# A change to a kernel

A Trainium2 kernel in Tile for eight cores. Each change is traced through the code before it is run; then its result is given, and at the end why.

## The inputs

From the reference program:

~~~python
D_MODEL = 1024
BATCH = 1
SEQ = 512
DEPTH = 1
N_MEM = 256
XATTN_HEADS = 4
XATTN_HEAD_DIM = D_MODEL // XATTN_HEADS
D_FF = 2816
GLA_HEADS = 4
GLA_DK = 64
GLA_DV = 128
GLA_KEY_W = GLA_HEADS * GLA_DK
GLA_VAL_W = GLA_HEADS * GLA_DV
GATE_RANK = 16
GATE_TAU = 16.0
CHUNK = 64
CONV_W = 512
CONV_K = 3
D_MIX = GLA_VAL_W + CONV_W
EPS = 1e-6
IN_SPLITS = (GLA_KEY_W, GLA_KEY_W, GLA_VAL_W, GLA_VAL_W, GATE_RANK, GATE_RANK,
             CONV_W, CONV_W, CONV_W)
D_IN = sum(IN_SPLITS)
kernel_name = "hybrid_gla_shortconv_macaron_memxattn"
_drawn_inputs = setup_float32
def setup_float32(seed: int = 0) -> dict:
    key = jax.random.key(0)
    ks = iter(jax.random.split(key, 40))
    def dense(shape, fan_in):
        return jax.random.normal(next(ks), shape, jnp.float32) * (fan_in ** -0.5)
    def gain(shape):
        return 1.0 + 0.02 * jax.random.normal(next(ks), shape, jnp.float32)
    def small(shape, scale=0.02, offset=0.0):
        return offset + scale * jax.random.normal(next(ks), shape, jnp.float32)
    L = DEPTH
    return {
        "x": jax.random.normal(next(ks), (BATCH, SEQ, D_MODEL), jnp.float32),
        "mem": jax.random.normal(next(ks), (BATCH, N_MEM, D_MODEL), jnp.float32),
        "ffn1_norm": gain((L, D_MODEL)),
        "ffn1_w_gate": dense((L, D_MODEL, D_FF), D_MODEL),
        "ffn1_w_up": dense((L, D_MODEL, D_FF), D_MODEL),
        "ffn1_w_down": dense((L, D_FF, D_MODEL), D_FF),
        "mix_norm": gain((L, D_MODEL)),
        "w_in": dense((L, D_MODEL, D_IN), D_MODEL),
        "gate_fwd_w": dense((L, GATE_RANK, GLA_KEY_W), GATE_RANK),
        "gate_fwd_b": small((L, GLA_KEY_W), 0.5, 1.0),
        "gate_bwd_w": dense((L, GATE_RANK, GLA_KEY_W), GATE_RANK),
        "gate_bwd_b": small((L, GLA_KEY_W), 0.5, 1.0),
        "gla_norm": gain((L, GLA_VAL_W)),
        "conv_w": dense((L, CONV_K, CONV_W), CONV_K),
        "conv_b": small((L, CONV_W)),
        "w_out": dense((L, D_MIX, D_MODEL), D_MIX),
        "xattn_norm": gain((L, D_MODEL)),
        "mem_norm": gain((L, D_MODEL)),
        "xattn_w_q": dense((L, D_MODEL, D_MODEL), D_MODEL),
        "xattn_w_kv": dense((L, D_MODEL, 2 * D_MODEL), D_MODEL),
        "xattn_w_o": dense((L, D_MODEL, D_MODEL), D_MODEL),
        "ffn2_norm": gain((L, D_MODEL)),
        "ffn2_w_gate": dense((L, D_MODEL, D_FF), D_MODEL),
        "ffn2_w_up": dense((L, D_MODEL, D_FF), D_MODEL),
        "ffn2_w_down": dense((L, D_FF, D_MODEL), D_FF),
        "final_norm": gain((D_MODEL,)),
    }
def setup_float32(seed=0):
    import zlib
    import numpy as np
    out = dict(_drawn_inputs(seed))
    spreads = {}
    factors = {'ffn1_norm': 4.826,
     'gate_bwd_w': 2.696,
     'gla_norm': 8.0,
     'conv_b': 5.562,
     'xattn_norm': 8.0,
     'mem_norm': 8.0,
     'ffn2_norm': 8.0,
     'final_norm': 2.805}
    for name, (base, spread) in spreads.items():
        noise = np.random.default_rng([zlib.crc32(name.encode()), seed]).standard_normal(out[name].shape)
        drawn = base * np.exp(spread * noise) if base else spread * noise
        out[name] = __import__('jax').numpy.asarray(drawn.astype(out[name].dtype))
    for name, factor in factors.items():
        out[name] = (out[name] * factor).astype(out[name].dtype)
    return out
def setup_inputs():
    return {k: jnp.asarray(v).astype(jnp.bfloat16) for k, v in setup_float32(0).items()}
~~~

## The kernel

This version passes the check below. Lines that stand in the diff are not repeated here, as marked.

~~~python
import concourse.bass as bass
import concourse.masks as masks
from concourse import mybir
BF = mybir.dt.bfloat16
F32 = mybir.dt.float32
HF = mybir.dt.float16
AF = mybir.ActivationFunctionType
OP = mybir.AluOpType
GROUP = [list(range(8))]
EPS = 1e-6
XS = 1.0 / 16
NB, BT = 2, 256
FT = [(0, 128), (128, 128), (256, 96)]
def input_shard_spec():
    a = ("core_a", "core_b", "hbm")
    h = ("core_a", "core_b")
    return {
        "ffn1_w_gate": (None, None, a), "ffn1_w_up": (None, None, a), "ffn1_w_down": (None, None, a),
        "ffn2_w_gate": (None, None, a), "ffn2_w_up": (None, None, a), "ffn2_w_down": (None, None, a),
        "mix_norm": (None, a), "xattn_norm": (None, a), "ffn2_norm": (None, a), "final_norm": (a,),
        "gate_fwd_w": (None, None, h), "gate_bwd_w": (None, None, h),
        "gate_fwd_b": (None, h), "gate_bwd_b": (None, h),
        "gla_norm": (None, a), "conv_w": (None, None, a), "conv_b": (None, a),
        "w_out": (None, None, a), "xattn_w_q": (None, None, h), "xattn_w_o": (None, None, a),
    }
def kernel(tc, ins, outs):
    nc = tc.nc
    ET = mybir.EngineType
    with (
        tc.sbuf_pool(name="w", bufs=1) as wp,
        tc.sbuf_pool(name="t", bufs=2) as tp,
        tc.psum_pool(name="pa", bufs=6) as pa,
        tc.psum_pool(name="pb", bufs=2) as pb,
    ):
        with tc.manual_schedule(engines={ET.PE, ET.DVE, ET.Activation, ET.Pool, ET.SP}):
            _body(tc, nc, ins, outs, wp, tp, pa, pb)
def _body(tc, nc, ins, outs, wp, tp, pa, pb):
    V, S, P, G, Q = nc.vector, nc.scalar, nc.tensor, nc.gpsimd, nc.sync
    mm = P.matmul
    def W(shape, dt, name, tag=None, bufs=None):
        return wp.tile(shape, dt, name=name, tag=tag or name, bufs=bufs)
    def PA(name="pa"):
        return pa.tile([128, 512], F32, name=name, tag="pa")
    def PB(name="pb"):
        return pb.tile([128, 512], F32, name=name, tag="pb")
    def PBh(name="pbh"):
        return pb.tile([128, 1024], HF, name=name, tag="pb")
    def PBb(name="pbb"):
        return pb.tile([128, 1024], BF, name=name, tag="pb")
    warm = W([128, 256], BF, "warm")
    V.memset(warm[:], 0.0)
    identb = W([128, 128], BF, "identb")
# ... lines 53 to 76 stand in the diff
    Q.dma_start(out=rows[8:16, :], in_=ins["mem_norm"][0].rearrange("(k p) -> k p", p=128))
    for i, nm in ((16, "mix_norm"), (17, "xattn_norm"), (18, "ffn2_norm")):
        Q.dma_start(out=rows[i:i + 1, :], in_=ins[nm][:, :])
    Q.dma_start(out=rows[19:20, :], in_=ins["final_norm"].rearrange("(a b) -> a b", a=1))
    ld_dn(0)
    Q.dma_start(out=rows[20:21, 0:64], in_=ins["gate_fwd_b"][:, :])
    Q.dma_start(out=rows[20:21, 64:128], in_=ins["gate_bwd_b"][:, :])
    Q.dma_start(out=rows[21:22, 0:64], in_=ins["gla_norm"][:, :])
    Q.dma_start(out=rows[21:22, 64:128], in_=ins["conv_b"][:, :])
    Q.dma_start(out=rows[22:25, 64:128], in_=ins["conv_w"][0])
    wg2 = W([32, 2, 128], BF, "wg2")
    G.memset(wg2[:], 0.0)
    Q.dma_start(out=wg2[0:16, 0, 0:64], in_=ins["gate_fwd_w"][0])
    Q.dma_start(out=wg2[16:32, 1, 64:128], in_=ins["gate_bwd_w"][0])
    wi = W([128, 8, 544], BF, "wi")
    win = ins["w_in"][0].rearrange("(k p) n -> p k n", p=128)
    def ld(dst, off, n):
        Q.dma_start(out=wi[:, :, dst:dst + n], in_=win[:, :, bass.ds(off, n)])
    ld(384, 1536, 32)
    ld(256, 256 + hd * 64, 64)
    ld(320, 1568 + pid * 64, 64)
    ld(128, hd * 64, 64)
    ld(192, 2592 + pid * 64, 64)
    ld(416, 512 + pid * 64, 64)
    ld(480, 576 + hd * 256 - pid * 64, 64)
# ... lines 102 to 120 stand in the diff
    ones = W([128, 128], BF, "ones")
    V.memset(ones[:], 1.0)
    onesf = W([128, 128], F32, "onesf")
    V.memset(onesf[:], 1.0)
    eps = W([128, 1], F32, "eps")
    V.memset(eps[:], EPS)
    epsx = W([128, 1], F32, "epsx")
    V.memset(epsx[:], EPS * XS * XS)
    leig = W([128, 1], F32, "leig")
    V.memset(leig[:], -2.0794415416798357)
    identf = W([128, 128], F32, "identf")
    V.tensor_copy(identf[:], identb[:])
    ident = W([128, 128], HF, "ident")
    V.tensor_copy(ident[:], identb[:])
    carry = W([128, BT], F32, "carry")
    G.memset(carry[:], 1.0)
    G.memset(carry[:].rearrange("p (c t) -> p c t", t=64)[:, :, 0:1], 0.0)
    msk = W([128, 2, 128], BF, "msk")
    G.memset(msk[:], 1.0)
    G.affine_select(out=msk[:, 0, :], in_=msk[:, 0, :], compare_op=OP.is_ge, fill=0.0, base=0,
                    pattern=[[1, 128]], channel_multiplier=-1)
    G.affine_select(out=msk[:, 1, :], in_=msk[:, 1, :], compare_op=OP.is_ge, fill=0.0, base=0,
                    pattern=[[-1, 128]], channel_multiplier=1)
    G.memset(msk[0:64, 0, 64:128], 0.0)
    G.memset(msk[64:128, 1, 0:64], 0.0)
    g8 = W([128, 8], F32, "g8")
    gc = W([128, 32], F32, "gc")
    g8m = W([128, 8], F32, "g8m")
    ghalf = W([128, 4], F32, "ghalf")
    gx = W([128, 4], F32, "gx")
    def columns_first():
        ps = PBb()
        P.transpose(ps[:, 0:8], rows[0:8, :], identb[0:8, 0:8])
        V.tensor_scalar(out=g8[:], in0=ps[:, 0:8], scalar1=XS, scalar2=None, op0=OP.mult)
    def columns_rest():
        ps = PBb()
        P.transpose(ps[:, 0:32], rows[:, :], identb[0:32, 0:32])
        V.tensor_copy(gc[:], ps[:, 0:32])
        V.tensor_scalar(out=ghalf[:], in0=gc[:, 16:20], scalar1=8.0 * XS, scalar2=None, op0=OP.mult)
        V.tensor_scalar(out=gx[:], in0=gc[:, 16:20], scalar1=XS, scalar2=None, op0=OP.mult)
        V.tensor_scalar(out=g8m[:], in0=gc[:, 8:16], scalar1=XS, scalar2=None, op0=OP.mult)
# ... lines 162 to 168 stand in the diff
    xT = [W([128, 8, BT], HF, f"xT{b}") for b in range(NB)]
    memT = W([128, 8, 256], HF, "memT")
    xres = [[W([128, BT], F32, f"xres{s}{b}", f"xres{b}", 2) for b in range(NB)] for s in range(4)]
# ... lines 172 to 183 stand in the diff
    def rstd16(key, ss):
        l = tp.tile([128, 2], F32, name="ssl")
        S.activation(out=l[:], in_=ss[:], func=AF.Ln, scale=XS * XS / 1024, bias=epsx[:])
        c = W([128, 2], F32, f"col{key}")
        S.activation(out=c[:], in_=l[:], func=AF.Exp, scale=-0.5)
        col[key] = c
        return c
    def col_to_rows(key):
        c = col[key]
        dg = tp.tile([128, 2, 128], F32, name="dg")
        for t in range(2):
            V.tensor_scalar(out=dg[:, t, :], in0=identf[:], scalar1=c[:, t:t + 1], scalar2=None, op0=OP.mult)
        ps = PB("bcx")
        mm(ps[:, 0:BT], onesf[:], dg[:].rearrange("p a b -> p (a b)"), start=True, stop=True)
        bc[key] = W([128, BT], F32, f"bc{key}")
        S.copy(bc[key][:], ps[:, 0:BT])
    def residual(b):
        ps = PBb("res")
        for t in range(2):
            P.transpose(ps[:, t * 128:(t + 1) * 128], xn[:, 2 * b + t, bass.ds(pidp * 128, 128)], identb[:])
        V.tensor_copy(xres[0][b][:], ps[:, 0:BT])
        S.activation(out=xg[0][b][:], in_=xres[0][b][:], func=AF.Copy, scale=gx[:, 0:1])
    with tc.collective(
        replica_groups=GROUP, sems=32,
        shared_outs=flat(actg) + [t[:] for t in mixg] + flat(every[0:2]) + flat(ev8[0:2]),
    ) as cc:
        nsem = [0]
        def send(dst, src, repeat):
            sem = cc.sems[nsem[0]]
            nsem[0] += 1
            inc = cc.remote_dma_broadcast_einops(dst, src, remote_sem=sem, repeat=repeat)
            cc.wait_inc(sem, inc, acquire=[dst])
# ... lines 216 to 222 stand in the diff
            V.tensor_tensor(out=gs[:m], in0=pg[:m, 0:BT], in1=r[:m, :], op=OP.mult)
            sil = tp.tile([128, BT], HF, name="sil")
            S.activation(out=sil[:m], in_=gs[:m], func=AF.Silu)
# ... lines 226 to 233 stand in the diff
                gu_act(b, f, pg, pu, r)
        def down(i, b):
# ... lines 236 to 242 stand in the diff
            y = ps[:, 0:BT]
            if r is not None:
                t = tp.tile([128, BT], F32, name="ybc")
                V.tensor_tensor(out=t[:], in0=y, in1=r[:], op=OP.mult)
                y = t[:]
            g = ghalf[:, s:s + 1] if half else gx[:, s:s + 1]
            xnew = xres[s + 1][b] if s < 3 else tp.tile([128, BT], F32, name="xlast")
            pay = tp.tile([128, BT], HF, name="pay")
            def do_xnew():
                V.scalar_tensor_tensor(out=xnew[:], in0=y, scalar=0.5 / XS if half else 1.0, in1=xres[s][b][:], op0=OP.mult, op1=OP.add)
            do_xnew()
            sq = tp.tile([128, BT], BF, name="sq")
            S.activation(out=sq[:], in_=xnew[:], func=AF.Square)
            xgo = tp.tile([128, BT], HF, name="xgo") if s == 3 else pay
            V.scalar_tensor_tensor(out=xgo[:], in0=y, scalar=g, in1=xg[s][b][:], op0=OP.mult, op1=OP.add)
            pq = PB("ssq")
            if s == 3:
                pt = PBh()
                for t in range(2):
                    P.transpose(pt[:, t * 128:(t + 1) * 128], xgo[:, t * 128:(t + 1) * 128], ident[:])
# ... lines 263 to 276 stand in the diff
            S.activation(out=r[:], in_=l[:], func=AF.Exp, scale=-0.5)
            return r
# ... lines 279 to 285 stand in the diff
            S.activation(out=c[:], in_=l[:], func=AF.Exp, scale=-0.5)
            return c
        sall = W([128, 8, 128], BF, "sall")
        G.memset(sall[0:64, 0, :], 0.0)
        G.memset(sall[64:128, 7, :], 0.0)
        qf = W([128, 512], BF, "qf")
        qb = W([128, 512], BF, "qb")
        G.memset(qf[64:128, :], 0.0)
        G.memset(qb[0:64, :], 0.0)
# ... lines 295 to 302 stand in the diff
        bgs = W([128, 512], HF, "bgs")
# ... lines 304 to 310 stand in the diff
            for k in range(8):
# ... lines 312 to 320 stand in the diff
            d = mx_[b]
            d["pk"] = PA("pk")
            proj(d["pk"], b, 256, 128)
        def mix_gate(b):
            d = mx_[b]
            pG = PB("pG")
            mm(pG[:, 0:BT], wg2[:, 0, :], d["zT"][:], start=True, stop=False)
            mm(pG[:, 0:BT], wg2[:, 1, :], d["zT"][:, ::-1], start=False, stop=True)
            gb = gc[:, 20:21]
            e1 = tp.tile([128, BT], F32, name="e1")
            S.activation(out=e1[:], in_=pG[:, 0:BT], func=AF.Abs, bias=gb)
            S.activation(out=e1[:], in_=e1[:], func=AF.Exp, scale=-1.0)
            S.activation(out=e1[:], in_=e1[:], func=AF.Ln, bias=1.0)
# ... lines 334 to 341 stand in the diff
            cch = cum[:].rearrange("p (c t) -> p c t", t=64)
            S.activation(out=dec[0:64, 4 * b:4 * b + 4], in_=cch[0:64, :, 63], func=AF.Exp, scale=1.0 / 16)
            S.activation(out=dec[64:128, 4 * b:4 * b + 4], in_=cch[64:128, ::-1, 63], func=AF.Exp, scale=1.0 / 16)
            S.activation(out=ep[:], in_=cum[:], func=AF.Exp, scale=1.0 / 16, bias=leig[:])
        def mix_kin(b):
            d = mx_[b]
            cols = slice(b * BT, b * BT + BT)
            pk, em = d["pk"], d["em"]
            V.tensor_tensor(out=kin[0:64, cols], in0=pk[0:64, 0:BT], in1=em[0:64, :], op=OP.mult)
            V.tensor_tensor(out=kin[64:128, cols], in0=pk[0:64, 0:BT], in1=em[64:128, ::-1], op=OP.mult)
            kst = d["kst"] = tp.tile([128, 4, 64], BF, name="kst")
            V.tensor_tensor(out=kst[:], in0=kin[:, cols].rearrange("p (c t) -> p c t", t=64),
                            in1=dec[:, 4 * b:4 * b + 4].unsqueeze(2).to_broadcast([128, 4, 64]), op=OP.mult)
        def mix_q(b):
            d = mx_[b]
            pq = PA("pq")
            proj(pq, b, 128, 128)
            d["pqn"] = tp.tile([128, BT], HF, name="pqn")
            V.tensor_tensor(out=d["pqn"][:], in0=pq[:, 0:BT], in1=d["bc"][:], op=OP.mult)
        def mix_qin(b):
            d = mx_[b]
            cols = slice(b * BT, b * BT + BT)
            V.tensor_tensor(out=qf[0:64, cols], in0=d["pqn"][0:64, :], in1=d["ep"][0:64, :], op=OP.mult)
# ... lines 365 to 371 stand in the diff
                    mm(pv[:, t * 128:(t + 1) * 128], every[0][b][:, k, t * 128:(t + 1) * 128], wi[:, k, 416:544], start=k == 0, stop=k == 7)
# ... lines 373 to 393 stand in the diff
            pat = PA("pat")
            for e, qx in ((0, qf), (1, qb)):
                for t in range(2):
                    sl = slice(b * BT + t * 128, b * BT + (t + 1) * 128)
                    mm(pat[:, (2 * t + e) * 128:(2 * t + e + 1) * 128], kin[:, sl], qx[:, sl], start=True, stop=True)
            for t in range(2):
                V.scalar_tensor_tensor(out=attm[:, :, 2 * b + t, :], in0=pat[:, t * 256:(t + 1) * 256].rearrange("p (e c) -> p e c", e=2),
                                       scalar=d["col"][:, t:t + 1], in1=msk[:], op0=OP.mult, op1=OP.mult)
        def mix_r(b):
            d = mx_[b]
            c0 = b * BT
            cols = slice(c0, c0 + BT)
            pr = PA("pr")
            proj(pr, b, 0, 128)
            V.tensor_tensor(out=bgs[64:128, cols], in0=d["pk"][64:128, 0:BT], in1=d["bc"][64:128, :], op=OP.mult)
# ... lines 409 to 435 stand in the diff
            for t in range(2):
                n = 2 * b + t
                o = po[:, t * 128:(t + 1) * 128]
                mm(o, vt[:, n, :], attm[:, 0, n, :], start=True, stop=False)
                mm(o, vt[:, n, :], attm[:, 1, n, :], start=False, stop=False)
                for e in range(2):
                    ch = 2 * n + e
                    oc = po[:, t * 128 + e * 64:t * 128 + (e + 1) * 64]
                    sl = slice(ch * 64, (ch + 1) * 64)
                    mm(oc, sall[:, ch, :], qf[:, sl], start=False, stop=False)
                    mm(oc, sall[:, ch, :], qb[:, sl], start=False, stop=e == 1)
        def mix_norm(b):
            d = mx_[b]
            c0 = b * BT
            po = d["po"]
            sq = tp.tile([128, BT], BF, name="sqo")
            S.activation(out=sq[:], in_=po[:, 0:BT], func=AF.Square)
            pn = PB("pn")
            mm(pn[:, 0:BT], ones[:], sq[:], start=True, stop=True)
            a1 = tp.tile([64, BT], F32, name="a1")
            V.scalar_tensor_tensor(out=a1[:], in0=po[0:64, 0:BT], scalar=gc[0:64, 21:22], in1=rsl[0:64, c0:c0 + BT], op0=OP.mult, op1=OP.mult)
            l = tp.tile([128, BT], F32, name="rl")
            S.activation(out=l[0:64, :], in_=pn[0:64, 0:BT], func=AF.Ln, scale=1.0 / 128, bias=eps[0:64, :])
            S.activation(out=l[0:64, :], in_=l[0:64, :], func=AF.Exp, scale=-0.5)
            V.tensor_tensor(out=mix[0:64, c0:c0 + BT], in0=a1[:], in1=l[0:64, :], op=OP.mult)
            send(mixg[b][:], mix[:, c0:c0 + BT], "R p f -> S p R f")
        def mix_out(b):
            ps = PA("pw")
            for R in range(8):
                mm(ps[:, 0:BT], wout[:, R, :], mixg[b][:, R, :], start=R == 0, stop=R == 7)
# ... lines 466 to 474 stand in the diff
                row_sums(memn, t, ss)
            rstd16("m", ss)
        def mem_kv(c):
            ps = PA("pkm")
            for k in range(8):
                mm(ps[:, 0:256], wkv[:, k, c * 128:(c + 1) * 128], memT[:, k, :], start=k == 0, stop=k == 7)
            for k in range(8):
                mm(ps[:, 256:512], memT[:, k, c * 128:(c + 1) * 128], wkv[:, k, 256:512], start=k == 0, stop=k == 7)
            V.tensor_tensor(out=kTm[:, c, :], in0=ps[:, 0:256], in1=bc["m"][:], op=OP.mult)
            S.activation(out=vm[:, c, :], in_=ps[:, 256:512], func=AF.Copy, scale=col["m"][:, c:c + 1])
        xa = {0: {}, 1: {}}
# ... lines 486 to 508 stand in the diff
            d = xa[b]
            pt = PBh("pt2")
            for c in range(2):
                P.transpose(pt[:, c * 128:(c + 1) * 128], d["pr"][:, c * 128:(c + 1) * 128], ident[:])
            pT = tp.tile([128, 2, 128], HF, name="pT")
            V.tensor_copy(pT[:].rearrange("p a b -> p (a b)"), pt[:, 0:256])
# ... lines 515 to 521 stand in the diff
        def xa_out(b):
            ps = PA("px")
            for h in range(4):
                for c in range(2):
                    mm(ps[:, 0:BT], wo[:, 2 * h + c, :], mixg[b][:, 2 * h:2 * h + 2, c * 128:(c + 1) * 128],
                       start=h == 0 and c == 0, stop=h == 3 and c == 1)
            update(2, b, ps, False, None)
        wps = PA("warm")
        for i in range(5):
# ... lines 531 to 573 stand in the diff
        mix_z(0)
# ... lines 575 to 633 stand in the diff
                else:
                    V.tensor_scalar(out=ot[:], in0=src, scalar1=c[:, t:t + 1], scalar2=None, op0=OP.mult)
                Q.dma_start(out=outs[0][0, b * BT + t * 128:b * BT + (t + 1) * 128, :], in_=ot[:].rearrange("p r d -> p (r d)"))
~~~

## The check

Each version is built for the chip and then run in the instruction-level simulator with its race detector on. The run must end, and the outputs must be finite and agree with the reference within bounds. A version can fail by a data race, a semaphore race, a deadlock, NaN or inf, wrong values, a read of memory that it has not written, or a refusal by the build. The simulator fills memory that was never written with NaN and refuses most reads of bytes that still belong to an earlier tile. Tile gives a tile its slot at its first write; tiles of one tag take their slots in the order in which the code first writes them, while other ready work may be reordered; a deadlock over slots is found when the kernel is built.

## Change 1, to the kernel above

~~~diff
--- before.py
+++ after.py
@@ -53,24 +53,28 @@
     masks.make_identity(nc, identb[:])
     rows = W([32, 128], BF, "rows")
     G.memset(rows[:], 0.0)
+    S.dma_start(out=rows[0:8, :], in_=ins["ffn1_norm"][0].rearrange("(k p) -> k p", p=128))
     S.preload_act_table_set("natural_log_exp_and_others")
-    S.dma_start(out=rows[0:8, :], in_=ins["ffn1_norm"][0].rearrange("(k p) -> k p", p=128))
     xn = W([128, 4, 1024], BF, "xn")
     xsrc = ins["x"][0].rearrange("(t p) d -> p t d", p=128)
     wgu = [W([128, 8, 704], BF, "wgu0", "wgu")]
     wdn = [W([128, 24, 128], BF, "wdn0", "wdn")]
     def ld_gu(i, k):
-        for c, nm in ((0, "gate"), (352, "up")):
-            src = ins[f"ffn{i + 1}_w_{nm}"][0].rearrange("(k p) n -> p k n", p=128)
-            Q.dma_start(out=wgu[i][:, k:k + 4, c:c + 352], in_=src[:, k:k + 4, :])
+        for c in (0, 352):
+            ld_g(i, c, k)
+    def ld_g(i, c, k):
+        src = ins[f"ffn{i + 1}_w_{'up' if c else 'gate'}"][0].rearrange("(k p) n -> p k n", p=128)
+        Q.dma_start(out=wgu[i][:, k:k + 4, c:c + 352], in_=src[:, k:k + 4, :])
     def ld_dn(i):
         src = ins[f"ffn{i + 1}_w_down"][0].rearrange("(r q) n -> q r n", q=352)
-        for f, (o, m) in enumerate(FT):
-            Q.dma_start(out=wdn[i][:m, 8 * f:8 * f + 8, :], in_=src[o:o + m, :, :])
-    Q.dma_start(out=xn[:, 0, :], in_=xsrc[:, 0, :])
-    Q.dma_start(out=xn[:, 1, :], in_=xsrc[:, 1, :])
-    ld_gu(0, 0)
+        s01 = src[0:256].rearrange("(p f) r n -> p r f n", f=2)
+        Q.dma_start(out=wdn[i][:, 0:16, :].rearrange("p (r f) n -> p r f n", f=2), in_=s01)
+        Q.dma_start(out=wdn[i][0:96, 16:24, :], in_=src[256:352, :, :])
+    Q.dma_start(out=xn[:, 0:2, 0:512], in_=xsrc[:, 0:2, 0:512])
+    Q.dma_start(out=xn[:, 0:2, 512:1024], in_=xsrc[:, 0:2, 512:1024])
+    ld_g(0, 0, 0)
     Q.dma_start(out=xn[:, 2:4, :], in_=xsrc[:, 2:4, :])
+    ld_g(0, 352, 0)
     ld_gu(0, 4)
     pid = Q.partition_id()
     hd = pid // 2
@@ -102,19 +106,23 @@
     ld(0, 1024 + pid * 64, 64)
     ld(64, 2080 + pid * 64, 64)
     memn = W([128, 2, 1024], BF, "memn")
-    Q.dma_start(out=memn[:], in_=ins["mem"][0].rearrange("(t p) d -> p t d", p=128))
     wkv = W([128, 8, 512], BF, "wkv")
-    kvs = ins["xattn_w_kv"][0].rearrange("(k p) n -> p k n", p=128)
-    Q.dma_start(out=wkv[:, :, 0:256], in_=kvs[:, :, bass.ds(hd * 256, 256)])
-    Q.dma_start(out=wkv[:, :, 256:512], in_=kvs[:, :, bass.ds(1024 + hd * 256, 256)])
     wout = W([128, 8, 128], BF, "wout")
-    for i in range(2):
-        Q.dma_start(out=wout[64 * i:64 * i + 64, :, :],
-                    in_=ins["w_out"][0, 512 * i:512 * i + 512, :].rearrange("(r p) n -> p r n", p=64))
     wq = W([128, 8, 256], BF, "wq")
-    Q.dma_start(out=wq[:], in_=ins["xattn_w_q"][0].rearrange("(k p) n -> p k n", p=128))
     wo = W([128, 8, 128], BF, "wo")
-    Q.dma_start(out=wo[:], in_=ins["xattn_w_o"][0].rearrange("(k p) n -> p k n", p=128))
+    def late_loads():
+        V.memset(memn[0:1, 0, 0:1], 0.0)
+        Q.dma_start(out=memn[:], in_=ins["mem"][0].rearrange("(t p) d -> p t d", p=128))
+        kvs = ins["xattn_w_kv"][0].rearrange("(k p) n -> p k n", p=128)
+        Q.dma_start(out=wkv[:, :, 0:256], in_=kvs[:, :, bass.ds(hd * 256, 256)])
+        Q.dma_start(out=wkv[:, :, 256:512], in_=kvs[:, :, bass.ds(1024 + hd * 256, 256)])
+    def later_loads():
+        for i in range(2):
+            Q.dma_start(out=wout[64 * i:64 * i + 64, :, :],
+                        in_=ins["w_out"][0, 512 * i:512 * i + 512, :].rearrange("(r p) n -> p r n", p=64))
+        Q.dma_start(out=wq[:], in_=ins["xattn_w_q"][0].rearrange("(k p) n -> p k n", p=128))
+        Q.dma_start(out=wo[:].rearrange("p (h c) n -> p h c n", c=2),
+                    in_=ins["xattn_w_o"][0].rearrange("(h p c) n -> p h c n", p=128, c=2))
     pidp = P.partition_id()
     jp = pidp % 2
     jv = V.partition_id() % 2
@@ -162,7 +170,7 @@
     actg = [[W([m, 8, BT], HF, f"actg{f}{b}") for f, (o, m) in enumerate(FT)] for b in range(NB)]
     mixg = [W([128, 8, BT], HF, f"mixg{b}") for b in range(NB)]
     every = [[W([128, 8, BT], HF, f"ev{s}{b}") for b in range(NB)] for s in range(2)]
-    ev8 = [[W([8, BT], F32, f"evq{s}{b}") for b in range(NB)] for s in range(2)]
+    ev8 = [[W([8, BT], BF, f"evq{s}{b}") for b in range(NB)] for s in range(2)]
     every += every
     ev8 += ev8
     flat = lambda ll: [t[:] for l in ll for t in l]
@@ -172,12 +180,13 @@
     xg = [[W([128, BT], F32, f"xg{s}{b}", f"xg{b}", 2) for b in range(NB)] for s in range(4)]
     bc = {}
     col = {}
-    def raw_T(src, t, dst, g):
+    def raw_T(src, t, dst, g, h):
         ps = PBb()
-        for k in range(8):
-            P.transpose(ps[:, k * 128:(k + 1) * 128], src[:, t, k * 128:(k + 1) * 128], identb[:])
-        V.tensor_tensor(out=dst, in0=ps[:].rearrange("p (k t) -> p k t", k=8),
-                        in1=g.unsqueeze(2).to_broadcast([128, 8, 128]), op=OP.mult)
+        for k in range(4):
+            for i in range(2):
+                P.transpose(ps[:, (2 * k + i) * 128:(2 * k + i + 1) * 128], src[:, t + i, (4 * h + k) * 128:(4 * h + k + 1) * 128], identb[:])
+        V.tensor_tensor(out=dst[:, 4 * h:4 * h + 4, :], in0=ps[:].rearrange("p (k t) -> p k t", k=4),
+                        in1=g[:, 4 * h:4 * h + 4].unsqueeze(2).to_broadcast([128, 4, BT]), op=OP.mult)
     def row_sums(src, t, ss):
         junk = tp.tile([128, 1024], BF, name="junk", tag="junk", bufs=1)
         S.activation(out=junk[:], in_=src[:, t, :], func=AF.Square, accum_out=ss[:, t % 2:t % 2 + 1])
@@ -216,7 +225,7 @@
         def gu_mm(i, rhs, f, c, ps, ks):
             o, m = FT[f]
             for k in ks:
-                mm(ps[:m, 0:BT], wgu[i][:, k, c + o:c + o + m], rhs[:, k, :], start=k == 0, stop=k == 7)
+                mm(ps[:m, 0:BT], wgu[i][:, k, c + f:c + 256:2] if f < 2 else wgu[i][:, k, c + 256:c + 352], rhs[:, k, :], start=k == 0, stop=k == 7)
         def gu_act(b, f, pg, pu, r):
             o, m = FT[f]
             gs = tp.tile([128, BT], F32, name="gs")
@@ -226,8 +235,8 @@
             act = tp.tile([128, BT], HF, name="act", bufs=4)
             V.scalar_tensor_tensor(out=act[:m], in0=pu[:m, 0:BT], scalar=XS, in1=sil[:m], op0=OP.mult, op1=OP.mult)
             send(actg[b][f][:], act[:m], "R p f -> S p R f")
-        def gu(i, b, rhs, r):
-            for f in range(3):
+        def gu(i, b, rhs, r, fs=range(3)):
+            for f in fs:
                 pg, pu = PA("pg"), PA("pu")
                 gu_mm(i, rhs, f, 0, pg, range(8))
                 gu_mm(i, rhs, f, 352, pu, range(8))
@@ -236,7 +245,7 @@
             ps = PA("pd")
             for f, (o, m) in enumerate(FT):
                 for R in range(8):
-                    mm(ps[:, 0:BT], wdn[i][:m, 8 * f + R, :], actg[b][f][:, R, :],
+                    mm(ps[:, 0:BT], wdn[i][:m, 2 * R + f if f < 2 else 16 + R, :], actg[b][f][:, R, :],
                        start=f == 0 and R == 0, stop=f == 2 and R == 7)
             return ps
         def update(s, b, ps, half, r):
@@ -263,14 +272,14 @@
                 V.tensor_copy(pay[:], pt[:, 0:BT])
             send(every[s][b][:], pay[:], "R p f -> S p R f")
             mm(pq[0:1, 0:BT], ones[:, 0:1], sq[:], start=True, stop=True)
-            sqr = tp.tile([1, BT], F32, name="sqr")
+            sqr = tp.tile([1, BT], BF, name="sqr")
             V.tensor_copy(sqr[:], pq[0:1, 0:BT])
             send(ev8[s][b][:], sqr[:], "R p f -> S (R p) f")
             if s < 3:
                 S.activation(out=xg[s + 1][b][:], in_=xnew[:], func=AF.Copy, scale=gx[:, s + 1:s + 2])
         def rms_rows(s, b):
             ps = PB("rms")
-            mm(ps[:, 0:BT], onesf[0:8, :], ev8[s][b][:], start=True, stop=True)
+            mm(ps[:, 0:BT], ones[0:8, :], ev8[s][b][:], start=True, stop=True)
             l = tp.tile([128, BT], F32, name="rl")
             S.activation(out=l[:], in_=ps[:, 0:BT], func=AF.Ln, scale=XS * XS / 1024, bias=epsx[:])
             r = W([128, BT], F32, f"bc{s}{b}", f"bcs{b}", 2)
@@ -279,7 +288,7 @@
         def rms_cols(s, b):
             ps = PB("rmsc")
             for t in range(2):
-                mm(ps[:, t:t + 1], ev8[s][b][:, t * 128:(t + 1) * 128], onesf[0:8, 0:1], start=True, stop=True)
+                mm(ps[:, t:t + 1], ev8[s][b][:, t * 128:(t + 1) * 128], ones[0:8, 0:1], start=True, stop=True)
             l = tp.tile([128, 2], F32, name="rcl")
             S.activation(out=l[:], in_=ps[:, 0:2], func=AF.Ln, scale=XS * XS / 1024, bias=epsx[:])
             c = W([128, 2], F32, f"rc{s}{b}")
@@ -295,8 +304,6 @@
         kin = W([128, 512], BF, "kin")
         dec = W([128, 8], F32, "dec")
         vt = W([128, 4, 128], HF, "vt")
-        veo = W([128, 4, 2, 128], HF, "veo")
-        G.memset(veo[:], 0.0)
         u = W([128, 514], HF, "u")
         G.memset(u[64:128, 0:1], 0.0)
         G.memset(u[64:128, 513:514], 0.0)
@@ -304,7 +311,9 @@
         rsl = W([128, 512], HF, "rsl")
         attm = W([128, 2, 4, 128], BF, "attm")
         mix = W([128, 512], HF, "mix")
-        cv = W([128, 512], HF, "cv")
+        dcw = W([128, 3, 128], BF, "dcw")
+        G.memset(u[0:64, :], 0.0)
+        G.memset(dcw[:], 0.0)
         dS = {}
         mx_ = {0: {}, 1: {}}
         def proj(ps, b, c, m):
@@ -312,9 +321,9 @@
                 mm(ps[:m, 0:BT], wi[:, k, c:c + m], every[0][b][:, k, :], start=k == 0, stop=k == 7)
         def mix_z(b):
             d = mx_[b]
+            r = d["bc"] = rms_rows(0, b)
             pz = PA("pz")
             proj(pz, b, 384, 32)
-            r = d["bc"] = rms_rows(0, b)
             d["zT"] = tp.tile([32, BT], HF, name="zT")
             V.tensor_tensor(out=d["zT"][:], in0=pz[0:32, 0:BT], in1=r[0:32, :], op=OP.mult)
         def mix_k(b):
@@ -334,8 +343,11 @@
             g1 = tp.tile([128, BT], F32, name="g1")
             V.tensor_scalar(out=g1[:], in0=pG[:, 0:BT], scalar1=gb, scalar2=0.0, op0=OP.add, op1=OP.min)
             V.tensor_tensor(out=g1[:], in0=g1[:], in1=e1[:], op=OP.subtract)
-            cum = tp.tile([128, BT], F32, name="cum")
+            cum = d["cum"] = tp.tile([128, BT], F32, name="cum")
             V.tensor_tensor_scan(out=cum[:], data0=carry[:], data1=g1[:], initial=0.0, op0=OP.mult, op1=OP.add)
+        def mix_exp(b):
+            d = mx_[b]
+            cum = d["cum"]
             ep = d["ep"] = tp.tile([128, BT], F32, name="ep")
             em = d["em"] = tp.tile([128, BT], F32, name="em")
             S.activation(out=em[:], in_=cum[:], func=AF.Exp, scale=-1.0 / 16)
@@ -365,7 +377,7 @@
             V.tensor_tensor(out=qb[64:128, cols], in0=d["pqn"][0:64, :], in1=d["ep"][64:128, ::-1], op=OP.mult)
         def mix_v(b):
             d = mx_[b]
-            c = d["col"] = rms_cols(0, b)
+            c = d["col"]
             pv = PA("pv")
             for t in range(2):
                 for k in range(8):
@@ -373,21 +385,21 @@
             for t in range(2):
                 n = 2 * b + t
                 S.activation(out=vt[:, n, :], in_=pv[:, t * 128:(t + 1) * 128], func=AF.Copy, scale=c[:, t:t + 1])
-            for t in range(2):
-                n = 2 * b + t
-                G.tensor_copy(veo[0:64, n, 0, :], vt[0:64, n, :])
-                G.tensor_copy(veo[64:128, n, 1, :], vt[64:128, n, :])
+        def mix_kT(b):
+            d = mx_[b]
+            pt = PBb("pt")
+            for t in range(2):
+                P.transpose(pt[:, t * 128:(t + 1) * 128], d["kst"][:, 2 * t:2 * t + 2, :].rearrange("p a b -> p (a b)"), identb[:])
+            d["kT"] = tp.tile([128, 2, 128], BF, name="kT")
+            for t in range(2):
+                S.activation(out=d["kT"][:, t, :], in_=pt[:, t * 128:(t + 1) * 128], func=AF.Copy, scale=d["col"][:, t:t + 1])
         def mix_dS(b):
             d = mx_[b]
-            pt = PBb("pt")
-            for t in range(2):
-                P.transpose(pt[:, t * 128:(t + 1) * 128], d["kst"][:, 2 * t:2 * t + 2, :].rearrange("p a b -> p (a b)"), identb[:])
-            kT = tp.tile([128, 2, 128], BF, name="kT")
-            for t in range(2):
-                S.activation(out=kT[:, t, :], in_=pt[:, t * 128:(t + 1) * 128], func=AF.Copy, scale=d["col"][:, t:t + 1])
             pS = PA("pS")
             for t in range(2):
-                mm(pS[:, t * 256:(t + 1) * 256], kT[:, t, :], veo[:, 2 * b + t, :, :].rearrange("p a b -> p (a b)"), start=True, stop=True)
+                for e in range(2):
+                    sl = slice(64 * e, 64 * e + 64)
+                    mm(pS[:, (2 * t + e) * 128:(2 * t + e + 1) * 128], d["kT"][sl, t, :], vt[sl, 2 * b + t, :], start=True, stop=True)
             dS[b] = pS
         def mix_att(b):
             d = mx_[b]
@@ -409,27 +421,29 @@
             rcg = d["rcg"] = tp.tile([128, BT], HF, name="rcg")
             V.tensor_tensor(out=rcg[:], in0=pr[:, 0:BT], in1=d["bc"][:], op=OP.mult)
             G.tensor_tensor(out=u[64:128, 1 + c0:1 + c0 + BT], in0=rcg[64:128, :], in1=d["pqn"][64:128, :], op=OP.mult)
+        def mix_silu(b):
+            rcg = mx_[b]["rcg"]
             e2 = tp.tile([64, BT], F32, name="e2")
             V.tensor_scalar(out=e2[:], in0=rcg[0:64, :], scalar1=-40.0, scalar2=None, op0=OP.max)
             S.activation(out=e2[:], in_=e2[:], func=AF.Exp, scale=-1.0)
             S.activation(out=e2[:], in_=e2[:], func=AF.Ln, bias=1.0)
             e3 = tp.tile([64, BT], HF, name="e3")
             S.activation(out=e3[:], in_=e2[:], func=AF.Exp, scale=-1.0)
-            V.tensor_tensor(out=rsl[0:64, cols], in0=rcg[0:64, :], in1=e3[:], op=OP.mult)
+            V.tensor_tensor(out=rsl[0:64, b * BT:b * BT + BT], in0=rcg[0:64, :], in1=e3[:], op=OP.mult)
         def st_f(n):
             V.scalar_tensor_tensor(out=sall[0:64, n + 1, :], in0=sall[0:64, n, :], scalar=dec[0:64, n:n + 1],
                                    in1=dS[n // 4][0:64, (n % 4) * 128:(n % 4 + 1) * 128], op0=OP.mult, op1=OP.add)
         def st_b(m):
             V.scalar_tensor_tensor(out=sall[64:128, m - 1, :], in0=sall[64:128, m, :], scalar=dec[64:128, m:m + 1],
                                    in1=dS[m // 4][64:128, (m % 4) * 128:(m % 4 + 1) * 128], op0=OP.mult, op1=OP.add)
+        def conv_w():
+            for i in range(3):
+                V.tensor_scalar(out=dcw[64:128, i, 64:128], in0=identb[64:128, 64:128], scalar1=gc[64:128, 22 + i:23 + i], scalar2=None, op0=OP.mult)
         def conv():
-            cw = lambda i: gc[64:128, 22 + i:23 + i]
-            t = tp.tile([128, 512], HF, name="cvt")
-            G.tensor_scalar(out=cv[64:128, :], in0=u[64:128, 1:513], scalar1=cw(1), scalar2=gc[64:128, 21:22], op0=OP.mult, op1=OP.add)
-            for i, o in ((0, 0), (2, 2)):
-                G.tensor_scalar(out=t[64:128, :], in0=u[64:128, o:o + 512], scalar1=cw(i), scalar2=None, op0=OP.mult)
-                G.tensor_tensor(out=cv[64:128, :], in0=t[64:128, :], in1=cv[64:128, :], op=OP.add)
-            G.tensor_tensor(out=mix[64:128, :], in0=cv[64:128, :], in1=bgs[64:128, :], op=OP.mult)
+            pc = PA("pc")
+            for i in range(3):
+                mm(pc[:], dcw[:, i, :], u[:, i:i + 512], start=i == 0, stop=i == 2)
+            V.scalar_tensor_tensor(out=mix[64:128, :], in0=pc[64:128, :], scalar=gc[64:128, 21:22], in1=bgs[64:128, :], op0=OP.add, op1=OP.mult)
         def mix_av(b):
             d = mx_[b]
             po = d["po"] = PA("po")
@@ -466,9 +480,8 @@
             update(1, b, ps, False, None)
         kTm = W([128, 2, 256], HF, "kTm")
         vm = W([128, 2, 256], HF, "vm")
-        def mem_T():
-            for t in range(2):
-                raw_T(memn, t, memT[:, :, t * 128:(t + 1) * 128], g8m[:])
+        def mem_T(h):
+            raw_T(memn, 0, memT, g8m, h)
         def mem_rms():
             ss = W([128, 2], F32, "ssm")
             for t in range(2):
@@ -486,23 +499,27 @@
         def xa_q(b):
             d = xa[b]
             hT = every[1][b]
+            r = rms_rows(1, b)
             pq = PA("pq2")
             for c in range(2):
                 for k in range(8):
                     mm(pq[:, c * 128:(c + 1) * 128], wq[:, k, c * 128:(c + 1) * 128], hT[:, k, bass.ds(jp * 128, 128)], start=k == 0, stop=k == 7)
-            r = rms_rows(1, b)
-            qT = tp.tile([128, 2, 128], HF, name="qT")
-            V.tensor_tensor(out=qT[:], in0=pq[:, 0:256].rearrange("p (c t) -> p c t", c=2),
+            d["qT"] = tp.tile([128, 2, 128], HF, name="qT")
+            V.tensor_tensor(out=d["qT"][:], in0=pq[:, 0:256].rearrange("p (c t) -> p c t", c=2),
                             in1=r[:, bass.ds(jv * 128, 128)].unsqueeze(1).to_broadcast([128, 2, 128]), op=OP.mult)
+        def xa_s(b):
+            d = xa[b]
             psc = PB("psc")
             for c in range(2):
-                mm(psc[:, 0:256], qT[:, c, :], kTm[:, c, :], start=c == 0, stop=c == 1)
+                mm(psc[:, 0:256], d["qT"][:, c, :], kTm[:, c, :], start=c == 0, stop=c == 1)
             mx = tp.tile([128, 1], F32, name="mx")
             V.reduce_max(mx[:], psc[:, 0:256], axis=mybir.AxisListType.X)
             V.tensor_scalar(out=mx[:], in0=mx[:], scalar1=-1.0 / 16, scalar2=None, op0=OP.mult)
             d["pr"] = tp.tile([128, 256], HF, name="pr")
             d["sm"] = tp.tile([128, 1], F32, name="sm")
             S.activation(out=d["pr"][:], in_=psc[:, 0:256], func=AF.Exp, scale=1.0 / 16, bias=mx[:], accum_out=d["sm"][:])
+        def xa_p(b):
+            d = xa[b]
             V.reciprocal(d["sm"][:], d["sm"][:])
             V.tensor_scalar(out=d["pr"][:], in0=d["pr"][:], scalar1=d["sm"][:], scalar2=None, op0=OP.mult)
         def xa_v(b):
@@ -515,7 +532,7 @@
             po = PA("po2")
             for c in range(2):
                 for m in range(2):
-                    mm(po[:, c * 128:(c + 1) * 128], vm[:, m, c * 128:(c + 1) * 128], pT[:, m, :], start=m == 0, stop=m == 1)
+                    mm(po[:, c * 128:(c + 1) * 128], vm[:, m, c::2], pT[:, m, :], start=m == 0, stop=m == 1)
             oT = tp.tile([128, 2, 128], HF, name="oT")
             S.copy(oT[:].rearrange("p a b -> p (a b)"), po[:, 0:256])
             send(mixg[b][:], oT[:].rearrange("p c t -> p (c t)"), "R p f -> S p R f")
@@ -531,43 +548,44 @@
             mm(wps[:, 0:256], warm[:, 0:128], warm[:], start=True, stop=True)
         ssx = [W([128, 2], F32, f"ssx{b}") for b in range(NB)]
         columns_first()
-        raw_T(xn, 0, xT[0][:, :, 0:128], g8[:])
+        raw_T(xn, 0, xT[0], g8, 0)
+        raw_T(xn, 0, xT[0], g8, 1)
         row_sums(xn, 0, ssx[0])
-        raw_T(xn, 1, xT[0][:, :, 128:256], g8[:])
         row_sums(xn, 1, ssx[0])
         rstd16("x0", ssx[0])
-        col_to_rows("x0")
         pgu = []
         for f in range(3):
             pgu.append((PA("pg"), PA("pu")))
         for f in range(3):
             gu_mm(0, xT[0], f, 0, pgu[f][0], range(4))
+        raw_T(xn, 2, xT[1], g8, 0)
         for f in range(3):
             gu_mm(0, xT[0], f, 352, pgu[f][1], range(4))
+        col_to_rows("x0")
         row_sums(xn, 2, ssx[1])
         row_sums(xn, 3, ssx[1])
         rstd16("x1", ssx[1])
         S.preload_act_table_set("silu_and_others")
-        raw_T(xn, 2, xT[1][:, :, 0:128], g8[:])
+        raw_T(xn, 2, xT[1], g8, 1)
         for f in range(3):
             gu_mm(0, xT[0], f, 0, pgu[f][0], range(4, 8))
+        for f in range(3):
             gu_mm(0, xT[0], f, 352, pgu[f][1], range(4, 8))
+            if f == 0:
+                col_to_rows("x1")
             gu_act(0, f, pgu[f][0], pgu[f][1], bc["x0"])
-            if f == 0:
-                raw_T(xn, 3, xT[1][:, :, 128:256], g8[:])
-        col_to_rows("x1")
+        gu(0, 1, xT[1], bc["x1"])
         columns_rest()
         residual(0)
         residual(1)
-        gu(0, 1, xT[1], bc["x1"])
+        conv_w()
         S.preload_act_table_set("natural_log_exp_and_others")
         update(0, 0, down(0, 0), True, bc["x0"])
-        mem_rms()
-        mem_T()
-        col_to_rows("m")
+        late_loads()
         update(0, 1, down(0, 1), True, bc["x1"])
         wgu.append(W([128, 8, 704], BF, "wgu1", "wgu"))
         wdn.append(W([128, 24, 128], BF, "wdn1", "wdn"))
+        later_loads()
         ld_gu(1, 0)
         ld_gu(1, 4)
         ld_dn(1)
@@ -575,59 +593,76 @@
         mix_k(0)
         mix_gate(0)
         mix_q(0)
+        mix_z(1)
+        mx_[0]["col"] = rms_cols(0, 0)
+        mix_exp(0)
         mix_kin(0)
         mix_v(0)
-        mix_z(1)
+        mix_gate(1)
+        mix_k(1)
         mix_qin(0)
-        mix_k(1)
-        mix_gate(1)
-        mix_dS(0)
-        mix_att(0)
+        mix_kT(0)
+        mx_[1]["col"] = rms_cols(0, 1)
+        mix_exp(1)
         mix_q(1)
         mix_kin(1)
+        mix_dS(0)
         mix_v(1)
+        mix_att(0)
+        mix_kT(1)
+        mix_qin(1)
         for n in range(4):
             st_f(n)
-        mix_qin(1)
         mix_r(0)
         mix_dS(1)
-        mix_att(1)
         for i in range(3):
             st_b(7 - i)
             st_f(4 + i)
+        mix_att(1)
         mix_r(1)
+        mix_silu(1)
+        mix_av(1)
         conv()
-        mix_av(1)
+        for i in range(4):
+            st_b(4 - i)
+        mix_norm(1)
+        mix_silu(0)
+        mix_av(0)
+        mem_rms()
+        mix_norm(0)
+        mem_T(0)
+        mem_T(1)
+        col_to_rows("m")
         mem_kv(0)
-        st_b(4)
-        st_b(3)
-        st_b(2)
-        st_b(1)
-        mix_norm(1)
-        mix_av(0)
+        mix_out(1)
         mem_kv(1)
-        mix_norm(0)
-        mix_out(1)
         mix_out(0)
         xa_q(1)
+        xa_s(1)
+        xa_q(0)
+        xa_p(1)
         xa_v(1)
-        xa_q(0)
+        xa_s(0)
+        xa_p(0)
         xa_v(0)
         xa_out(1)
         xa_out(0)
         r1 = rms_rows(2, 1)
+        pg, pu = PA("pg"), PA("pu")
+        gu_mm(1, every[2][1], 0, 0, pg, range(8))
+        gu_mm(1, every[2][1], 0, 352, pu, range(8))
         r0 = rms_rows(2, 0)
         S.preload_act_table_set("silu_and_others")
-        gu(1, 1, every[2][1], r1)
+        gu_act(1, 0, pg, pu, r1)
+        gu(1, 1, every[2][1], r1, (1, 2))
         gu(1, 0, every[2][0], r0)
         S.preload_act_table_set("natural_log_exp_and_others")
-        cols = {}
         for b, r in ((1, r1), (0, r0)):
             update(3, b, down(1, b), True, r)
         for b in (1, 0):
             c = rms_cols(3, b)
             for t in range(2):
-                ot = tp.tile([128, 8, 128], BF, name="ot")
+                ot = tp.tile([128, 8, 128], BF, name="ot", bufs=4)
                 src = every[3][b][:, :, t * 128:(t + 1) * 128]
                 if t:
                     S.activation(out=ot[:], in_=src, func=AF.Copy, scale=c[:, t:t + 1])
~~~

### Trace

1. The diff, in order.
 - Loads: the `rows` DMA moves ahead of the table preload; `ld_gu` is split into `ld_g`; `wdn` slots are renumbered; `xn` arrives in column halves.
 - `late_loads` and `later_loads` postpone `memn`, `wkv`, `wout`, `wq`, `wo`. `wo` gets a new row order.
 - `ev8`, `sqr` become BF, and `ones` replaces `onesf` in the rms matmuls.
 - `raw_T` handles two token tiles by four k.
 - `gu_mm` takes stride-2 columns; `down` uses new indices.
 - `veo`, `cv` go; `dcw` comes; `u[0:64]` is cleared.
 - `mix_exp`, `mix_kT`, `mix_silu`, `xa_s`, `xa_p` are split out.
 - `mix_dS` contracts over 64-partition slices.
 - `conv` moves to PE with PA tile `pc`.
 - `vm` is read as `c::2`, the main sequence is reordered, and `ot` gets four buffers.

2. Do the FFN permutations agree? For f=1, c=352, `c + f:c + 256:2` gives 353, 355, ..., 607: 128 columns, so output partition p holds q=2p+1. For f=0 it holds q=2p. `src[0:256]` under `"(p f) r n -> p r f n"` puts row 2p+f at `wdn` slot 2r+f. `down` reads `2 * R + f`: R=0 uses 0 and 1, R=3 uses 6 and 7, R=7 uses 14 and 15. The tail is columns 256 to 351 against slots 16 to 23, on 96 partitions, and partitions 96 to 127 there are not read because of `[:m`. The orders match.

3. Does `wo` match `vm`? `vm[:, m, c::2]` puts head dimension 2p+c on output partition p, 128 columns. `"(h p c) n -> p h c n"` puts row 256h+2p+c in slot 2h+c, and `xa_out` reads `2 * h + c` against the column half c of `mixg`. For h=3, c=1 that is slot 7 and row 769+2p. Consistent.

4. `raw_T`, h=1: k=0..3 reads source columns 512 to 1023 and writes PSUM blocks 2k+i = 0..7, all of one 2 KiB BF bank. The view `k=4` has 256 tokens per k, which matches `dst[:, 4:8, :]` and `g[:, 4:8]`. Both halves of `xT[0]` are written before `gu_mm`; both of `xT[1]` precede `gu(0, 1, ...)`; both of `memT` precede `mem_kv(0)`.

5. Are moved values available? `columns_rest` still precedes `residual`, `conv_w` and every update. `bc["x1"]` is made inside the f loop, before `gu(0, 1...)`. `col` for each b is set before that b's `mix_v`, `mix_kT` and `mix_att`. `mix_exp(b)` precedes `mix_kin(b)` and `mix_qin(b)`. `late_loads` precedes `mem_rms`; its one-element `V.memset` and the `memn` DMA overlap, a dependency that Tile tracks.

6. BF sums of squares: is precision lost? Each of eight terms is rounded by at most about 2^-9, and rstd halves the relative error. The matmul still accumulates FP32 in PSUM. Both operands are BF, with `ones[0:8, :]` set early. About 0.1 percent at most.

7. `conv`: `pc` is 512 FP32, one bank. `dcw` is cleared by G and filled by V only at `[64:128, i, 64:128]`. `u` rows 0 to 63 are cleared; columns 0 and 513 of the upper rows are cleared; `mix_r(0)` and `mix_r(1)` fill 1 to 512. i=0, 1, 2 read 0..511, 1..512, 2..513. Output partition 64+j gets tap i times `u`, then bias `gc[64:128, 21:22]`, then `bgs`. It runs before `mix_norm(1)` sends `mix`. `mix_silu` precedes each `mix_norm` that reads `rsl`.

8. State order: `st_f(0..6)` writes `sall` 1..7 below; `st_b(7,6,5)` writes 6,5,4 above. `mix_av(1)` reads chunks 4..7, complete. `st_b(4..1)` writes 3..0 before `mix_av(0)`. Indices hold.

9. PA slots, six: `pk0` lives to `mix_r(0)`, `pk1` to `mix_r(1)`, `pS0` to `st_b(1)`, `pS1` to `st_b(4)`. At `pr` of `mix_r(0)`: `pk0`, `pk1`, `pS0`, `pr`. At `pc`: `pS0`, `pS1`, `po`, `pc`. No more than six are needed at once. PB tiles are all short. In SBUF, `ot` adds 4096 bytes, while `veo` (2048), `cv` (1024), two `cvt` (2048) and the narrower `ev8` (2048) outweigh that plus `dcw` (768).

10. Sends: three for each of two FFNs, four updates, `mix_norm` and `xa_v` give 16 per b, 32 in all, as `sems=32`. Reuse of `mixg[1]` by `xa_v(1)`: `xa_q(1)` has awaited `every[1][1]` from all cores, each sent after that core's `mix_out(1)`. Reuse of `every[0]` by `update(2, ...)` comes after the attention payloads, later than every core's `mix_r`.

11. `mix_dS`. Formerly one matmul per t used all 128 rows, with `veo` zero-padded. Now `sl = slice(64 * e, 64 * e + 64)` and
 `mm(pS[:, (2 * t + e) * 128:...], d["kT"][sl, t, :], vt[sl, 2 * b + t, :], start=True, stop=True)`.
 Values: t=0,e=0 gives chunk 0 at columns 0..127; t=0,e=1 columns 128..255; t=1,e=1 columns 384..511. `dS` is read at `(n % 4) * 128`, so the arithmetic is right. A later `start` clears only bits, and no group here adds again.
 Which array rows? e=0 starts at partition 0, e=1 at partition 64: row tiles 0 and 64. Both outputs span all four quadrants of the single bank of `pS`. The Trainium skill's TensorE page says matmuls on distinct row groups run concurrently, starting about 4 ns apart.

12. Does anything order t=0,e=0 against t=0,e=1? No other PE instruction stands between them but weight loads, and those may be pulled ahead for a different row group. The only guard is PE queue order. The skill's PSUM page states that different row tiles may not access one bank at the same time, that software must synchronise them, and that such writes into one bank × quadrant raise a collision at four or more FP32 columns. Here there are 128 columns, and the pair occurs three times per call: 0→64, 64→0, 0→64. Tile adds queue order alone between two TensorE instructions, which does not cover this case. Nothing in the printed lines closes it.

13. Other partial-height matmuls, among them: `rms_cols` uses rows 0..7 for both t; `mix_gate` uses rows 0..31 for both; `down` tail rows start at 0. None alternates row tiles within a bank.

14. Weighing: permutations, lifetimes, reordering and remote reuse all close. The one open finding is the pair of row tiles writing `pS` at once, first in `mix_dS(0)`. How finely the simulator's detector models it is not shown, which leaves real room for a pass. The forecast is a PSUM bank conflict.

Verdict before the run: it fails with a data race (chance of passing: 42 in 100).

### Result

The version failed with a data race.

~~~text
concourse.bass_interp.WorkerRaceCondition: Worker process crashed during simulation: 1 (exit code 1), 2 (exit code 1), 3 (exit code 1), 4 (exit code 1), 5 (exit code 1), 6 (exit code 1), 7 (exit code 1), 8 (exit code 1)
Worker 1 raised bass_rust.PsumBankConflict: PSUM bank conflict (core 0): PE WRITE(pS_769) and the earlier PE WRITE(pS_769) both use PSUM bank 4, partitions 0-31, and nothing orders them: the earlier instruction is PE instruction #534 and engine PE is only synchronized with PE instructions through #512. PSUM collision: two Tensor Engine matmuls from different row tiles (stationary operands at SBUF partitions 0 and 64, tiling mode 64x128) write the same PSUM bank quadrant (partitions 0-127 and 0-127) without ordering. The PE array runs different row tiles of one tiling mode concurrently; on trn2 [cut]
Prior Instruction I-770 :  PE Matmult out=[dt.float32@pS_769_set:[[512, 128], [1, 128]]] in=[dt.float16@vt_241_set:[[512, 64], [1, 128]], dt.bfloat16@kT_738_set:[[256, 64], [1, 128]]] start_tensor_calc=True stop_tensor_calc=True tile_size=(64, 128) tile_position=(0, 0) ldweights=False  layer=timed_kernel
Current Instruction I-771 :  PE Matmult out=[dt.float32@pS_769_set+128:[[512, 128], [1, 128]]] in=[dt.float16@vt_241_set+32768:[[512, 64], [1, 128]], dt.bfloat16@kT_738_set+16384:[[256, 64], [1, 128]]] start_tensor_calc=True stop_tensor_calc=True tile_size=(64, 128) tile_position=(64, 0) ldweights=False  layer=timed_kernel
Prior Instruction Traceback:
File "kernel.py", line 36, in kernel
_body(tc, nc, ins, outs, wp, tp, pa, pb)
File "kernel.py", line 609, in _body
mix_dS(0)
File "kernel.py", line 402, in mix_dS
mm(pS[:, (2 * t + e) * 128:(2 * t + e + 1) * 128], d["kT"][sl, t, :], vt[sl, 2 * b + t, :], start=True, stop=True)
Current Ins
~~~

## Trying a fix

Steps 11 and 12 found this fault: I-770 uses row tile (0, 0), I-771 row tile (64, 0), both write `pS_769` in bank 4, and only queue order stands between them. A repair must give each row tile its own bank, keeping the 64-row contraction.

~~~diff
--- before.py
+++ after.py
@@ -396,9 +396,9 @@
         def mix_dS(b):
             d = mx_[b]
-            pS = PA("pS")
+            pS = [PA("pS") for e in range(2)]
             for t in range(2):
                 for e in range(2):
                     sl = slice(64 * e, 64 * e + 64)
-                    mm(pS[:, (2 * t + e) * 128:(2 * t + e + 1) * 128], d["kT"][sl, t, :], vt[sl, 2 * b + t, :], start=True, stop=True)
+                    mm(pS[e][:, t * 128:(t + 1) * 128], d["kT"][sl, t, :], vt[sl, 2 * b + t, :], start=True, stop=True)
             dS[b] = pS
         def mix_att(b):
@@ -433,8 +433,8 @@
         def st_f(n):
             V.scalar_tensor_tensor(out=sall[0:64, n + 1, :], in0=sall[0:64, n, :], scalar=dec[0:64, n:n + 1],
-                                   in1=dS[n // 4][0:64, (n % 4) * 128:(n % 4 + 1) * 128], op0=OP.mult, op1=OP.add)
+                                   in1=dS[n // 4][n % 2][0:64, (n % 4 // 2) * 128:(n % 4 // 2 + 1) * 128], op0=OP.mult, op1=OP.add)
         def st_b(m):
             V.scalar_tensor_tensor(out=sall[64:128, m - 1, :], in0=sall[64:128, m, :], scalar=dec[64:128, m:m + 1],
-                                   in1=dS[m // 4][64:128, (m % 4) * 128:(m % 4 + 1) * 128], op0=OP.mult, op1=OP.add)
+                                   in1=dS[m // 4][m % 2][64:128, (m % 4 // 2) * 128:(m % 4 // 2 + 1) * 128], op0=OP.mult, op1=OP.add)
         def conv_w():
             for i in range(3):
~~~

Each bank now receives one row tile per call, and chunk n is read from tile n % 2 at column block n % 4 // 2. The new risk is PA pressure: four `pS` tiles, `pk1` and `pat` fill six slots in `mix_att(1)`; later four `pS`, `po` and `pc` do. Each further tile waits only for reads that come earlier in the code, so no deadlock is expected. A remote race hidden by the first fault remains possible. Chance of passing: 85 in 100.

The patched version passed the check.

The run confirms that separate banks close the fault and that the program ends with right values; the patched version was not run on a chip. The patch cures the fault, gives up no part of the change, and costs one more PA tile per call. "fill six slots in `mix_att(1)`": `st_f(5)` and `st_b(5)` have already read chunk 5, so three `pS` tiles remain, five with `pk1` and `pat`. At `pc` it is again five. "must give each row tile its own bank": a completion wait would also order them.

## Why change 1 failed

The deciding rule stands in the message and in the Trainium skill's PSUM page: different row tiles must not write one bank at the same time, disjoint columns do not help, and software must order them. Before the change, zero halves in `veo` and full-height operands kept one row tile. A chip would be harmed (not run): the skill page measured error 1004 for such writes at four or more FP32 columns, and here there are 128.

The trace in hindsight. Steps 11 and 12 decided it, and their count of three adjacent pairs per call is right. Step 6's bound is too small by a factor of two: BF keeps eight significant bits, so rounding costs up to about 2^-8 per term, and rstd is off by up to about 0.2 percent; the patched version's pass shows that the check's bounds allow it. Step 1's "`xn` arrives in column halves" is true only of token tiles 0 and 1; tiles 2 and 3 still come in one DMA. Step 9's "At `pc`: `pS0`, `pS1`, `po`, `pc`" recounts correctly for the failing version, and its SBUF sums too: 4096 + 768 against 7168. The first result settles the doubt in step 14 about the detector: it does check two PE writes from different row tiles. That run stopped in `mix_dS(0)` and settled nothing later. The patched version shares every later line except the places where `dS` is written and read, and its pass bears out the closing of the permutations, lifetimes, sends and remote reuse.

To carry over. When a matmul's contraction is cut into partition slices, compare the start partitions of the stationary operands, adjacent in the queue or not, and the PSUM banks that their matmuls write: different row tiles of one tiling mode into one bank × quadrant need an ordering beyond TensorE's queue.
